# A change to a kernel

A Trainium2 kernel in Tile for eight cores. Each change is traced through the code before it is run; then its result is given, and at the end why.

## The inputs

From the reference program:

~~~python
D_MODEL = 1024
BATCH = 1
SEQ = 256
DEPTH = 2
GRID_W = 64
CTX_LEN = 256
HEAD_DIM = 64
ROPE_FREQS = HEAD_DIM // 4
ROPE_THETA = 10000.0
Q_BLOCK = 128
EPS = 1e-6
ATTN_SCALE = HEAD_DIM ** -0.5
FOURIER_GROUP_DIM = 64
FOURIER_GROUPS = (3 * D_MODEL // 8) // FOURIER_GROUP_DIM
FOURIER_WIDTH = FOURIER_GROUPS * FOURIER_GROUP_DIM
DIFF_HEADS = D_MODEL // 256
DIFF_QK_WIDTH = DIFF_HEADS * 2 * HEAD_DIM
DIFF_V_DIM = 2 * HEAD_DIM
DIFF_V_WIDTH = DIFF_HEADS * DIFF_V_DIM
GQA_Q_HEADS = D_MODEL // 128
GQA_GROUP = 4
GQA_KV_HEADS = GQA_Q_HEADS // GQA_GROUP
GQA_Q_WIDTH = GQA_Q_HEADS * HEAD_DIM
GQA_KV_WIDTH = GQA_KV_HEADS * HEAD_DIM
CONV_WIDTH = 3 * D_MODEL // 8
CONV_KERNEL = 31
N_BRANCHES = 4
D_FF = 4 * D_MODEL
N_MOD = 6
KV_SIZES = (DIFF_QK_WIDTH, DIFF_V_WIDTH, GQA_KV_WIDTH, GQA_KV_WIDTH)
REST_SIZES = (FOURIER_WIDTH, DIFF_QK_WIDTH, GQA_Q_WIDTH, 2 * CONV_WIDTH, N_BRANCHES * D_MODEL)
KV_COLS = sum(KV_SIZES)
IN_COLS = KV_COLS + sum(REST_SIZES)
~~~

The reference program's inputs, by name, type and shape, before any split over the cores:

~~~text
x: bfloat16 [1, 256, 1024]
c: bfloat16 [1, 1024]
ctx: bfloat16 [1, 256, 1024]
c_ctx: bfloat16 [1024]
w_mod: bfloat16 [2, 1024, 6144]
b_mod: bfloat16 [2, 6144]
g_pre_mix: bfloat16 [2, 1024]
g_post_mix: bfloat16 [2, 1024]
g_pre_mlp: bfloat16 [2, 1024]
g_post_mlp: bfloat16 [2, 1024]
w_in: bfloat16 [2, 1024, 7552]
q_norm: bfloat16 [2, 64]
k_norm: bfloat16 [2, 64]
diff_lambda: bfloat16 [2, 4, 64]
diff_subln: bfloat16 [2, 128]
conv_dw: bfloat16 [2, 31, 384]
conv_dw_bias: bfloat16 [2, 384]
conv_ln_g: bfloat16 [2, 384]
conv_ln_b: bfloat16 [2, 384]
w_br_fourier: bfloat16 [2, 384, 1024]
w_br_diff: bfloat16 [2, 512, 1024]
w_br_gqa: bfloat16 [2, 512, 1024]
w_br_conv: bfloat16 [2, 384, 1024]
w_out: bfloat16 [2, 1024, 1024]
w_ff1: bfloat16 [2, 1024, 4096]
w_ff2: bfloat16 [2, 4096, 1024]
~~~

## The kernel

This version passes the check below. Parts that the changes do not touch are left out, as marked.

~~~python
import contextlib
import math
import numpy as np
import ml_dtypes
from concourse import mybir
import concourse.bass as bass
BF = mybir.dt.bfloat16
H = mybir.dt.float16
F32 = mybir.dt.float32
A = mybir.ActivationFunctionType
ALU = mybir.AluOpType
AX = mybir.AxisListType
G8 = [list(range(8))]
ALLAX = ("core_a", "core_b", "hbm")
EPS = 1e-6
SCL = 64 ** -0.5
def input_shard_spec():
    return {
# ... lines 19 to 25 stand in the diff
        "w_br_diff": (None, None, ALLAX),
        "w_br_gqa": (None, None, ALLAX),
        "w_br_conv": (None, None, ALLAX),
        "conv_dw": (None, None, ALLAX),
        "conv_dw_bias": (None, ALLAX),
        "conv_ln_g": (None, ALLAX),
        "conv_ln_b": (None, ALLAX),
    }
def _bf(a):
    return np.ascontiguousarray(a, dtype=np.float32).astype(ml_dtypes.bfloat16)
def _consts():
    n = np.arange(256)
    ang = 2 * np.pi * np.outer(n, n) / 256
    cs256 = np.concatenate([np.cos(ang), np.sin(ang)], axis=1) / 16
    m = np.arange(64)
    a64 = 2 * np.pi * np.outer(m, m) / 64
    cs64 = np.concatenate([np.cos(a64), -np.sin(a64)], axis=1) / 8
    tok = np.arange(256)
    row, col = tok // 64, tok % 64
    inv = 10000.0 ** (-np.arange(16) / 16.0)
    d = np.arange(64)
    pos = np.where((d // 32)[:, None] == 0, row[None, :], col[None, :]).astype(np.float64)
    th = pos * inv[d % 16][:, None]
    cosT = np.concatenate([np.cos(th)] * 2, axis=0)
    sinT = np.concatenate([np.sin(th)] * 2, axis=0)
    P = np.zeros((128, 128))
# ... lines 52 to 59 left out
    cb = np.concatenate([np.eye(128), P, blk, np.ones((128, 128))], axis=1)
    return cs256.astype(np.float16), cs64.astype(np.float16), np.concatenate([cosT, sinT], axis=1).astype(np.float32), cb.astype(np.float16), _bf(np.eye(128))
def kernel(tc, ins, outs):
    nc = tc.nc
    nc.scalar.preload_act_table_set("natural_log_exp_and_others")
    pid = nc.partition_id()
    head = pid // 2
    half = pid % 2
    kvh = pid // 4
    fgrp = nc.vector.snap(pid) if False else None
    cs256_d, cs64_d, rope_d, cb_d, idb_d = [nc.inline_tensor(a, name=n) for a, n in zip(_consts(), ("cs256", "cs64", "rope", "cb", "idb"))]
    def dep(frm, to, sync=False):
        tc.add_manual_dep(
            frm.ins, to.ins.name,
# ... lines 74 to 76 left out
    with tc.tile_pool(name="w", bufs=1) as wp, tc.tile_pool(name="act", bufs=1) as ap_, \
            tc.tile_pool(name="tmp", bufs=2) as tp, tc.tile_pool(name="sm", bufs=4) as sp, \
            tc.tile_pool(name="psA", bufs=4, space=bass.MemoryType.PSUM) as psA, \
            tc.tile_pool(name="psB", bufs=2, space=bass.MemoryType.PSUM) as psB, \
            tc.tile_pool(name="psC", bufs=2, space=bass.MemoryType.PSUM) as psC, contextlib.ExitStack() as ctx_:
        last_mm = {}
        ctx_.enter_context(tc.manual_schedule(engines={mybir.EngineType.PE}))
        def group(key, ps, pairs):
            n = len(pairs)
            first = last = None
            for i, (l, r) in enumerate(pairs):
                last = nc.tensor.matmul(ps, l, r, start=(i == 0), stop=(i == n - 1))
                if first is None:
                    first = last
            if key is not None:
                if key in last_mm:
                    dep(first, last_mm[key])
                last_mm[key] = last
            return last
        uid = [0]
        def U(s):
            uid[0] += 1
            return f"{s}_{uid[0]}"
        def bankA(dt=F32, n=512):
            return psA.tile([128, n], dt, name=U("psA"), tag="A")
        def bankB(dt=F32, n=512):
            return psB.tile([128, n], dt, name=U("psB"), tag="B")
        def bankC(dt=F32, n=512):
            return psC.tile([128, n], dt, name=U("psC"), tag="C")
        eps_t = ap_.tile([128, 1], F32, name="eps_t")
        nc.vector.memset(eps_t[:], EPS)
        epsf = ap_.tile([128, 1], F32, name="epsf")
        nc.vector.memset(epsf[:], EPS / 256)
        one_t = ap_.tile([128, 1], F32, name="one_t")
        nc.vector.memset(one_t[:], 1.0)
        st1 = ap_.tile([128, 128], BF, name="st1")
        st2 = ap_.tile([128, 128], BF, name="st2")
        st3 = ap_.tile([128, 128], BF, name="st3")
# ... lines 115 to 117 left out
        cc_raw = ap_.tile([128, 2], BF, name="cc_raw")
        nc.sync.dma_start(out=cc_raw[:, 0:1], in_=ins["c"][0].rearrange("(p o) -> p o", o=1))
        nc.sync.dma_start(out=cc_raw[:, 1:2], in_=ins["c_ctx"][:].rearrange("(p o) -> p o", o=1))
        wm = [None, None]
        def load_wm(l, eng, split):
            t = wp.tile([128, 6144], BF, name=f"wm{l}", tag="wm")
            wm[l] = t
            r = []
            for a, b in split:
                r.append(eng.dma_start(out=t[:, a:b], in_=ins["w_mod"][l][:, a:b]))
            return r
        wmt = wp.tile([128, 6144], BF, name="wm0", tag="wm")
        wm[0] = wmt
        nc.sync.dma_start(out=wmt[:, 0:2048], in_=ins["w_mod"][0][:, 0:2048])
        xin = {}
        xin_all = wp.tile([128, 4, 1024], BF, name="xin_all", tag="w2")
        for s in ("x", "ctx"):
            for i in range(2):
                t = xin_all[:, len(xin), :]
                nc.sync.dma_start(out=t, in_=ins[s][0, i * 128:(i + 1) * 128, :])
                xin[s, i] = t
        identb = ap_.tile([128, 128], BF, name="identb")
        nc.scalar.dma_start(out=identb[:], in_=idb_d[:, :])
        nc.scalar.dma_start(out=st1[0:96, :], in_=ins["b_mod"].rearrange("l (c p) -> (l c) p", p=128))
        nc.scalar.dma_start(out=st1[96:112, :], in_=ins["g_pre_mix"].rearrange("l (c p) -> (l c) p", p=128))
        cb = ap_.tile([128, 4, 128], H, name="cb")
        nc.scalar.dma_start(out=cb[:], in_=cb_d[:, :].rearrange("p (a b) -> p a b", a=4))
        identf = ap_.tile([128, 128], F32, name="identf")
        nc.gpsimd.tensor_copy(identf[:], cb[:, 0, :])
        ident, rotP, blk, ones = [cb[:, i, :] for i in range(4)]
        for l in range(2):
            nc.gpsimd.dma_start(out=st3[64 + 32 * l:64 + 32 * l + 31, 0:48], in_=ins["conv_dw"][l])
            nc.gpsimd.dma_start(out=st3[64 + 32 * l:64 + 32 * l + 30, 64:112], in_=ins["conv_dw"][l, 1:31, :])
        nc.gpsimd.dma_start(out=st2[48:50, 0:64], in_=ins["q_norm"][:, :])
        nc.gpsimd.dma_start(out=st2[48:50, 64:128], in_=ins["k_norm"][:, :])
# ... lines 153 to 156 left out
        own = ap_.tile([64, 1024], BF, name="own")
        lvt = ap_.tile([128, 2, 4, 64], BF, name="lvt")
        def late_params():
            def ld(out, in_):
                dep(nc.gpsimd.dma_start(out=out, in_=in_), gate[0])
            ld(st2[52:54, 0:48], ins["conv_dw_bias"][:, :])
            ld(st2[54:56, 0:48], ins["conv_ln_g"][:, :])
            ld(st2[56:58, 0:48], ins["conv_ln_b"][:, :])
            ld(st2[50:52, :], ins["diff_subln"][:, :])
            ld(st2[0:16, :], ins["g_post_mix"].rearrange("l (c p) -> (l c) p", p=128))
            ld(st2[16:32, :], ins["g_pre_mlp"].rearrange("l (c p) -> (l c) p", p=128))
            ld(st2[32:48, :], ins["g_post_mlp"].rearrange("l (c p) -> (l c) p", p=128))
            ld(lvt[:].rearrange("p l a d -> p (l a d)"), ins["diff_lambda"].rearrange("l a d -> (l a d)").partition_broadcast(128))
            ld(own[0:32, :], ins["x"][0, bass.ds(pid * 32, 32), :])
            ld(own[32:64, :], ins["ctx"][0, bass.ds(pid * 32, 32), :])
        W = {}
        chain = []
        class Eng:
            def dma_start(self, out, in_):
                i = nc.sync.dma_start(out=out, in_=in_)
                if len(chain) >= depth[0]:
                    dep(i, chain[-depth[0]], sync=True)
                elif gate:
                    dep(i, gate[0], sync=False)
                if hold:
                    dep(i, hold[0], sync=True)
                    hold.clear()
                chain.append(i)
                return i
        gate, hold, depth = [], [], [4]
        ENG = Eng()
        def load_win(l, eng):
            wi = ins["w_in"][l]
            def ld(name, offs, width, total):
                t = wp.tile([128, 8, total], BF, name=f"{name}{l}", tag=name)
                W[name, l] = t
                for dst, o in offs:
                    eng.dma_start(out=t[:, :, dst:dst + width], in_=wi[:, bass.ds(o, width)].rearrange("(k p) f -> p k f", p=128))
                return t
            t3 = wp.tile([128, 8, 112], BF, name=f"wc{l}", tag="wc")
            W["wc", l] = t3
            nc.gpsimd.memset(t3[:, :, 48:64], 0.0)
            eng.dma_start(out=t3[:, :, 0:48], in_=wi[:, bass.ds(2688 + pid * 48, 48)].rearrange("(k p) f -> p k f", p=128))
            eng.dma_start(out=t3[:, :, 64:112], in_=wi[:, bass.ds(3072 + pid * 48, 48)].rearrange("(k p) f -> p k f", p=128))
            ld("wdk", [(0, head * 128)], 128, 128)
            if l == 0:
                eng.dma_start(out=rope[:], in_=rope_d[:, :].rearrange("p (a t) -> p a t", a=2))
            t = wp.tile([128, 8, 256], BF, name=f"wtok{l}", tag="wtok")
            W["wtok", l] = t
            eng.dma_start(out=t[:, :, 0:128], in_=wi[:, bass.ds(512 + head * 128, 128)].rearrange("(k p) f -> p k f", p=128))
            eng.dma_start(out=t[:, :, 128:192], in_=wi[:, bass.ds(1152 + kvh * 64, 64)].rearrange("(k p) f -> p k f", p=128))
            eng.dma_start(out=t[:, :, 192:256], in_=wi[:, bass.ds(1280 + (pid % 6) * 64, 64)].rearrange("(k p) f -> p k f", p=128))
            t2 = wp.tile([128, 8, 128], BF, name=f"wg{l}", tag="wg")
            W["wg", l] = t2
            eng.dma_start(out=t2[:, :, 64:128], in_=wi[:, bass.ds(1024 + kvh * 64, 64)].rearrange("(k p) f -> p k f", p=128))
            eng.dma_start(out=t2[:, :, 0:64], in_=wi[:, bass.ds(2176 + pid * 64, 64)].rearrange("(k p) f -> p k f", p=128))
            ld("wdq", [(0, 1664 + head * 128)], 128, 128)
        def load_wgt(l, eng):
            wi = ins["w_in"][l]
            t4 = wp.tile([128, 8, 4, 128], BF, name=f"wgt{l}", tag="wgt")
            W["wgt", l] = t4
            for b in range(4):
                eng.dma_start(out=t4[:, :, b, :], in_=wi[:, bass.ds(3456 + b * 1024 + pid * 128, 128)].rearrange("(k p) f -> p k f", p=128))
        def load_br(l, eng):
            t = wp.tile([128, 4, 128], BF, name=f"wbd{l}", tag="wbd")
            W["wbd", l] = t
            eng.dma_start(out=t[:], in_=ins["w_br_diff"][l].rearrange("(k p) f -> p k f", p=128))
            t = wp.tile([128, 8, 128], BF, name=f"wbgf{l}", tag="wbgf")
            W["wbgf", l] = t
            eng.dma_start(out=t[0:64, :, :], in_=ins["w_br_gqa"][l].rearrange("(k p) f -> p k f", p=64))
            eng.dma_start(out=t[64:128, 0:6, :], in_=ins["w_br_fourier"][l].rearrange("(k p) f -> p k f", p=64))
# ... lines 228 to 236 stand in the diff
            for k in range(0, 8, 4):
                eng.dma_start(out=t[:, k:k + 4, :], in_=ins["w_ff1"][l, k * 128:(k + 4) * 128, :].rearrange("(k p) f -> p k f", p=128))
            t = wp.tile([128, 4, 1024], BF, name=f"w2{l}", tag="w2")
            W["w2", l] = t
            for k in range(0, 4, 2):
                eng.dma_start(out=t[:, k:k + 2, :], in_=ins["w_ff2"][l, k * 128:(k + 2) * 128, :].rearrange("(k p) f -> p k f", p=128))
        def gather(src, dst, pattern, stream, xns=3500):
            with tc.collective(replica_groups=G8, shared_outs=[dst], sems=1, stream=stream) as cc:
                (recv,) = cc.sems
                inc = cc.remote_dma_broadcast_einops(dst, src, remote_sem=recv, repeat=pattern)
                cc.wait_inc(recv, inc, acquire=[dst], expected_ns=xns)
                return cc.last_trigger
        T_, mark = {}, {}
        start_ = contextlib.ExitStack()
        start_.enter_context(tc.manual_schedule(engines={mybir.EngineType.DVE, mybir.EngineType.Activation}))
        csil = ap_.tile([128, 2], H, name="csil")
        ce = ap_.tile([128, 2], F32, name="ce")
        cm = ap_.tile([128, 2], F32, name="cm")
        nc.vector.tensor_scalar(cm[:], cc_raw[:], -40.0, None, op0=ALU.max)
        nc.scalar.activation(ce[:], cm[:], A.Exp, scale=-1.0)
        nc.vector.tensor_scalar(ce[:], ce[:], 1.0, None, op0=ALU.add)
        nc.vector.reciprocal(ce[:], ce[:])
        nc.vector.tensor_tensor(csil[:], ce[:], cc_raw[:], op=ALU.mult)
        mods = [ap_.tile([128, 48, 2], F32, name=f"mods{l}") for l in range(2)]
        def mod_part(l, c0, c1, stream):
            n = c1 - c0
            ps = bankC()
            for c in range(c0, c1):
                nc.tensor.matmul(ps[:, 2 * (c - c0):2 * (c - c0) + 2], wm[l][:, c * 128:(c + 1) * 128], csil[:], start=True, stop=True)
# ... lines 266 to 268 left out
            trig = gather(src[:], dst[:], "R p f -> S p R f", stream, 3000)
            def fin():
                red = ap_.tile([128, 2 * n], F32, name=U("mred"))
                nc.vector.reduce_sum(red[:], dst[:].rearrange("p r f -> p f r"), axis=AX.X)
                nc.vector.tensor_tensor(mods[l][:, c0:c1, :], red[:].rearrange("p (c s) -> p c s", s=2), bmod[l][:, c0:c1].unsqueeze(2).to_broadcast([128, n, 2]), op=ALU.add)
            return trig, fin
        SH1, G1, GX1, SH2, G2, GX2 = {}, {}, {}, {}, {}, {}
        SI = {"x": 0, "ctx": 1}
        def mod_first(l):
            for s in ("x", "ctx"):
# ... lines 279 to 281 left out
                nc.vector.scalar_tensor_tensor(t[:], mods[l][:, 8:16, si], 1.0, gpm[l], op0=ALU.add, op1=ALU.mult)
                G1[l, s] = t[:]
        def mod_rest(l, streams=("x", "ctx")):
            for s in streams:
                si = SI[s]
                t = ap_.tile([128, 8], F32, name=f"GX1{l}{s}")
                nc.vector.tensor_tensor(t[:], mods[l][:, 16:24, si], gpo[l], op=ALU.mult)
                GX1[l, s] = t[:]
                SH2[l, s] = mods[l][:, 24:32, si]
                t = ap_.tile([128, 8], F32, name=f"G2{l}{s}")
                nc.vector.scalar_tensor_tensor(t[:], mods[l][:, 32:40, si], 1.0, gpl[l], op0=ALU.add, op1=ALU.mult)
                G2[l, s] = t[:]
                t = ap_.tile([128, 8], F32, name=f"GX2{l}{s}")
                nc.vector.tensor_tensor(t[:], mods[l][:, 40:48, si], gpol[l], op=ALU.mult)
                GX2[l, s] = t[:]
# ... lines 297 to 299 left out
        def to_cols(st, pv):
            ps = bankC(BF, 128)
            nc.tensor.transpose(ps[:], st[:], identb[:])
# ... lines 303 to 312 left out
        def x_tr(s):
            xps[s] = []
            for hf in range(2):
                ps = bankB(BF, 1024)
                xps[s].append(ps)
                for i in range(2):
                    for c in range(4):
                        nc.tensor.transpose(ps[:, c * 256 + i * 128:c * 256 + i * 128 + 128], xin[s, i][:, (4 * hf + c) * 128:(4 * hf + c + 1) * 128], identb[:])
        def x_sq(s, i):
            j = 2 * SI[s] + i
            junk = wp.tile([128, 1024], H, name=U("junk"), tag="wo")
            nc.scalar.activation(junk[:], xin[s, i], A.Square, accum_out=ssq[:, j:j + 1])
        def x_rms(s):
            si = SI[s]
            jj = slice(2 * si, 2 * si + 2)
            nc.scalar.activation(rst[:, jj], ssq[:, jj], A.Ln, scale=1.0 / 1024, bias=eps_t[:])
            nc.scalar.activation(rst[:, jj], rst[:, jj], A.Exp, scale=-0.5)
# ... lines 330 to 334 left out
        def x_rb(s):
            rb = bankC()
            key = U("rb")
            for i in range(2):
                group(key, rb[:, i * 128:i * 128 + 128], [(h_[:, i:i + 1].to_broadcast([128, 128]), ident) for h_ in T_["rhl", s]])
            rbs = tp.tile([128, 256], F32, name=U("rbs"), tag="rbs", bufs=1)
            nc.scalar.activation(rbs[:], rb[:, 0:256], A.Copy)
            T_["rbs", s] = rbs
            xnT[s] = wp.tile([128, 8, 256], F32, name=f"xnT{s}", tag="w1")
        def x_norm(s, hf):
            nc.vector.tensor_tensor(xnT[s][:, 4 * hf:4 * hf + 4, :], xps[s][hf][:].rearrange("p (c t) -> p c t", c=4), T_["rbs", s][:].unsqueeze(1).to_broadcast([128, 4, 256]), op=ALU.mult)
# ... lines 346 to 348 left out
        def conv_weights(l):
            t = cdg[l]
            base = 64 + 32 * l
            for p0 in (0, 64):
                nc.gpsimd.tensor_tensor(t[p0:p0 + 48, :, :], ident[p0:p0 + 48, p0:p0 + 48].unsqueeze(1).to_broadcast([48, 16, 48]),
                                        pv3[p0:p0 + 48, base:base + 32].rearrange("p (i two) -> p i two", two=2)[:, :, 0].unsqueeze(2).to_broadcast([48, 16, 48]), op=ALU.mult)
        to_cols(st3, pv3)
        def x_mod(s, hf):
            if hf == 0:
                hT[0, s] = ap_.tile([128, 8, 256], H, name=f"hT0{s}", tag=f"hT{s}")
            t = hT[0, s]
            for c in range(4 * hf, 4 * hf + 4):
                o = t[:, c, :]
                i_ = xnT[s][:, c, :]
                if c % 4 in ((3,) if hf == 0 else (0, 1, 2)):
                    nc.vector.tensor_scalar(o, i_, G1[0, s][:, c:c + 1], SH1[0, s][:, c:c + 1], op0=ALU.mult, op1=ALU.add)
                else:
                    nc.scalar.activation(o, i_, A.Identity, scale=G1[0, s][:, c:c + 1], bias=SH1[0, s][:, c:c + 1])
# ... lines 367 to 380 left out
        load_win(0, ENG)
        load_wgt(0, ENG)
        ENG.dma_start(out=cs256[:], in_=cs256_d[:, :].rearrange("(k p) f -> p k f", p=128))
        ENG.dma_start(out=cs64[:], in_=cs64_d[:, :])
        for k in range(2048, 6144, 2048):
            ENG.dma_start(out=wmt[:, k:k + 2048], in_=ins["w_mod"][0][:, k:k + 2048])
        xres = {}
# ... lines 388 to 408 left out
        def lambdas():
# ... lines 410 to 416 left out
            nc.scalar.activation(le[:], ls[:], A.Exp)
            for l in range(2):
                t = ap_.tile([128, 1], F32, name=f"nlam{l}")
                nc.gpsimd.tensor_tensor(t[:], le[:, 2 * l + 1:2 * l + 2], le[:, 2 * l:2 * l + 1], op=ALU.subtract)
                nc.gpsimd.tensor_scalar(t[:], t[:], -lam_init[l], None, op0=ALU.add)
                nlam.append(t)
        def residual():
            pso = bankC(BF, 512)
            for c in range(8):
                nc.tensor.transpose(pso[:, c * 64:(c + 1) * 64], own[:, c * 128:(c + 1) * 128], identb[0:64, 0:64])
            pov = pso[:].rearrange("p (c s t) -> p c s t", c=8, s=2)
            for si, s in enumerate(("x", "ctx")):
                t = ap_.tile([128, 8, 32], F32, name=f"xres0{s}")
                nc.vector.tensor_copy(t[:], pov[:, :, si, :])
                xres[s] = t
        def sig_in(in_, shape, tagp):
            m = tp.tile(shape, F32, name=U("sgm"), tag=tagp + "m", bufs=2 if tagp == "gt" else 1)
            nc.vector.tensor_scalar(m[:], in_, -40.0, None, op0=ALU.max)
            return m
        def sig_out(out, m, n):
            e = nc.scalar.activation(m[:], m[:], A.Exp, scale=-1.0)
            nc.scalar.activation(m[:], m[:], A.Ln, bias=one_t[0:n, :])
            nc.scalar.activation(out, m[:], A.Exp, scale=-1.0)
# ... lines 440 to 445 left out
        def kv_tiles(l):
            dk = ap_.tile([128, 512], H, name=f"dk{l}", tag="dk", bufs=2)
            gk = ap_.tile([64, 512], H, name=f"gk{l}", tag="gk", bufs=2)
            v = ap_.tile([128, 4, 192], H, name=f"v{l}", tag="v", bufs=2)
# ... lines 450 to 452 left out
        def p_dk(l, s):
            dk, gk, v = KV[l]
            ps = bankA()
            group(None, ps[:, 0:256], [(W["wdk", l][:, c, :], rhs(l, s, c)) for c in range(8)])
            if s == "ctx":
                nc.scalar.activation(dk[:, 256:512], ps[:, 0:256], A.Copy)
                return
            kb = tp.tile([128, 256], H, name=U("kb"), tag="kb")
            nc.scalar.activation(kb[:], ps[:, 0:256], A.Copy)
            T_["dk", l] = (ps, kb)
        def p_dk2(l):
            ps, kb = T_["dk", l]
            dk = KV[l][0]
            ps2 = bankC()
# ... lines 467 to 471 left out
            nc.vector.tensor_tensor(dk[:, 0:256], t1[:], t2[:], op=ALU.add)
        def p_tok(l, s, kvonly=False, mid=None, bank=None):
# ... lines 474 to 478 left out
            key = U("tok")
            for i in range(2):
                if i == 1 and mid is not None:
                    mid()
                group(key, pv[:, i, 0:nw], [(hT[l, s][:, c, i * 128:(i + 1) * 128], W["wtok", l][:, c, 0:nw]) for c in range(8)])
            nc.scalar.activation(v[:, t0:t0 + 2, :], pv[:, :, 0:192], A.Copy)
# ... lines 485 to 488 left out
        def p_wg(l, s):
            ps = bankA()
            qk = ps[:, 0:256]
            group(None, qk, [(W["wg", l][:, c, :], rhs(l, s, c)) for c in range(8)])
            sq = tp.tile([128, 256], H, name=U("gsq"), tag="gsq")
            nc.scalar.activation(sq[:], qk, A.Square, scale=1.0 / 16)
            a = None
            if s == "x":
                a = tp.tile([128, 256], H, name=U("ga"), tag="ga")
                nc.scalar.activation(a[:], qk, A.Identity, scale=qkn[l], bias=0.0)
            T_["wg", l, s] = (ps, sq, a)
        def p_wg2(l, s, kvonly=False):
            ps, sq, a = T_["wg", l, s]
            dk, gk, v = KV[l]
            qk = ps[:, 0:256]
            ps3 = bankC()
            nc.tensor.matmul(ps3[:, 0:256], blk, sq[:], start=True, stop=True)
            r = tp.tile([128, 256], F32, name=U("gr"), tag="gr")
            nc.scalar.activation(r[:], ps3[:, 0:256], A.Ln, scale=256.0 / 64, bias=eps_t[:])
            nc.scalar.activation(r[:], r[:], A.Exp, scale=-0.5)
# ... lines 509 to 515 left out
            else:
                ps2 = bankC()
# ... lines 518 to 522 left out
                nc.vector.tensor_tensor(t1[:], t1[:], t2[:], op=ALU.add)
# ... lines 524 to 526 left out
        def p_hq(l, s):
            hq = tp.tile([128, 8, 128], H, name=U("hq"), tag="hq", bufs=1)
            nc.vector.tensor_copy(hq[:], hT[l, s][:, :, bass.ds(half * 128, 128)])
            T_["hq", l, s] = hq
        def p_dq(l, s):
            hq = T_["hq", l, s]
            ps = bankA()
            group(None, ps[:, 0:128], [(W["wdq", l][:, c, :], hq[:, c, :]) for c in range(8)])
            if s == "ctx":
                dq = tp.tile([128, 128], H, name=U("dq"), tag="dq")
                nc.scalar.activation(dq[:], ps[:, 0:128], A.Copy, scale=-SCL)
                T_["dq", l, s] = dq
            else:
                qb = tp.tile([128, 128], H, name=U("qb"), tag="qb")
                nc.scalar.activation(qb[:], ps[:, 0:128], A.Copy)
                T_["dqp", l] = (ps, qb)
        def p_dq2(l):
            ps, qb = T_["dqp", l]
            dq = tp.tile([128, 128], H, name=U("dq"), tag="dq")
            ps2 = bankC()
# ... lines 547 to 551 left out
            nc.vector.tensor_tensor(dq[:], t1[:], t2[:], op=ALU.add)
            T_["dq", l, "x"] = dq
        YC = {}
        def c_glu(l, s):
            ps = bankA()
            g = ps[0:112, 0:256]
            group(None, g, [(W["wc", l][:, c, :], rhs(l, s, c)) for c in range(8)])
            sg = tp.tile([48, 256], F32, name=U("cvs"), tag="cvs", bufs=1)
# ... lines 560 to 577 left out
        def c_stat(l, s, after=None):
# ... lines 579 to 611 left out
        def c_out(l, s):
# ... lines 613 to 615 left out
            key = U("cb")
# ... lines 617 to 634 left out
        def warm(n):
            ps = bankB()
            for _ in range(n):
                nc.tensor.matmul(ps[:], ident, cb[:].rearrange("p a b -> p (a b)"), start=True, stop=True)
# ... lines 639 to 657 left out
        def softmax(ps, nk, mul=None, after=None):
# ... lines 659 to 662 left out
            e = nc.scalar.activation(p[:], ps, A.Exp, bias=mn[:], scale=-1.0, accum_out=sm[:])
# ... lines 664 to 666 left out
        def softmax2(p, sm, mul):
            nc.vector.reciprocal(sm[:], sm[:])
            dg = tp.tile([128, 128], H, name=U("dg"), tag="dg", bufs=4)
            if mul is None:
                nc.vector.tensor_scalar(dg[:], ident, sm[:], None, op0=ALU.mult)
            else:
                nc.vector.tensor_scalar(dg[:], ident, sm[:], mul, op0=ALU.mult, op1=ALU.mult)
# ... lines 674 to 676 left out
        def a_ds(l, s, after=None):
# ... lines 678 to 680 left out
            pss = [bankB() for _ in range(2)]
            for j in range(2):
                nc.tensor.matmul(pss[j][:, 0:nk], dq[64 * j:64 * j + 64, :], dk[64 * j:64 * j + 64, k0:k0 + nk], start=True, stop=True)
            T_["da", l, s] = [softmax(pss[j][:, 0:nk], nk, None if j == 0 else nlam[l][:], after) for j in range(2)]
        def a_gs(l, s, after=None):
# ... lines 686 to 688 left out
            pss = [bankA() for _ in range(2)]
            for i in range(2):
                nc.tensor.matmul(pss[i][:, 0:nk], gq[:, i * 128:(i + 1) * 128], gk[:, k0:k0 + nk], start=True, stop=True)
            T_["pT", l, s] = []
            for i in range(2):
                T_["pT", l, s].append(softmax(pss[i][:, 0:nk], nk, None, after))
# ... lines 695 to 698 left out
        def b_rot(l):
# ... lines 700 to 702 left out
            pr = bankC()
# ... lines 704 to 714 left out
            def two():
                nc.vector.tensor_tensor(q2[:], pr[:, 256:384], ropeh[:, 1, :], op=ALU.mult)
                nc.vector.tensor_tensor(q1[:], psq[:, 0:128], ropeh[:, 0, :], op=ALU.mult)
                nc.vector.tensor_tensor(dk[:, 0:256], t1[:], t2[:], op=ALU.add)
                nc.vector.tensor_tensor(dq[:], q1[:], q2[:], op=ALU.add)
            return one, two
        def b_wg2(l):
            ps, sq, a = T_["wg", l, X]
            dk, gk, v = KV[l]
            qk = ps[:, 0:256]
            pr = bankC()
            key = U("wg")
            group(key, pr[:, 0:256], [(blk, sq[:])])
            group(key, pr[:, 256:512], [(rotP, a[:])])
# ... lines 729 to 733 left out
            def act():
                nc.scalar.activation(r[:], pr[:, 0:256], A.Ln, scale=256.0 / 64, bias=eps_t[:])
                nc.scalar.activation(r[:], r[:], A.Exp, scale=-0.5)
            def dve():
                nc.vector.scalar_tensor_tensor(t1[:], qk, qkn[l], rope[:, 0, :], op0=ALU.mult, op1=ALU.mult)
                nc.vector.tensor_tensor(t2[:], pr[:, 256:512], rope[:, 1, :], op=ALU.mult)
                nc.vector.tensor_tensor(t1[:], t1[:], t2[:], op=ALU.add)
# ... lines 741 to 743 left out
        def b_kc(l):
            dk, gk, v = KV[l]
            ps = bankA()
            key = U("kc")
            group(key, ps[:, 0:256], [(W["wg", l][:, c, :], rhs(l, C, c)) for c in range(8)])
            sq = tp.tile([128, 256], H, name=U("gsq"), tag="gsq")
            nc.scalar.activation(sq[:], ps[:, 0:256], A.Square, scale=1.0 / 16)
            b_sc(l, 0)
            ps3 = bankC()
            nc.tensor.matmul(ps3[:, 0:256], blk, sq[:], start=True, stop=True)
            group(key, ps[:, 256:512], [(W["wdk", l][:, c, :], rhs(l, C, c)) for c in range(8)])
            r = tp.tile([128, 256], F32, name=U("gr"), tag="gr")
            nc.scalar.activation(r[:], ps3[:, 0:256], A.Ln, scale=256.0 / 64, bias=eps_t[:])
            nc.scalar.activation(r[:], r[:], A.Exp, scale=-0.5)
            nc.scalar.activation(dk[:, 256:512], ps[:, 256:512], A.Copy)
            nc.vector.scalar_tensor_tensor(gk[:, 256:512], ps[64:128, 0:256], qkn[l][64:128, :], r[64:128, :], op0=ALU.mult, op1=ALU.mult)
        def b_dn(l, s):
            o, osq = T_["do", l, s]
            y1 = y1_tile(l, s)
            pn = bankC()
            nc.tensor.matmul(pn[:, 0:128], ones, osq[:], start=True, stop=True)
            rr = tp.tile([128, 128], F32, name=U("orr"), tag="orr")
            nc.scalar.activation(rr[:], pn[:, 0:128], A.Ln, scale=1.0 / 128, bias=eps_t[:])
            nc.scalar.activation(rr[:], rr[:], A.Exp, scale=-0.5)
            return lambda: nc.vector.scalar_tensor_tensor(y1[:, 0:128], o, subl[l][:], rr[:], op0=ALU.mult, op1=ALU.mult)
        def b_cout(l, s):
            ab = T_["ab", l, s]
            yb = T_["yb", l, s][0]
            pb = bankC()
            key = U("cb")
            for k in range(2):
                for i in range(2):
                    group(key, pb[0:48, k * 256 + i * 128:k * 256 + i * 128 + 128],
                          [(ab[:, k, i:i + 1].to_broadcast([128, 48]), identf[:])])
            w = tp.tile([48, 256], F32, name=U("cw"), tag="cw", bufs=1)
            m = tp.tile([48, 256], F32, name=U("sgm"), tag="cv2m", bufs=1)
            s2 = tp.tile([48, 256], F32, name=U("cs2"), tag="cs2", bufs=1)
            T_["yc", l, s] = (w, s2)
            def dve(k):
# ... lines 783 to 785 left out
                else:
                    nc.vector.tensor_scalar(w[:], w[:], lng[l], lnb[l], op0=ALU.mult, op1=ALU.add)
                    nc.vector.tensor_scalar(m[:], w[:], -40.0, None, op0=ALU.max)
            def act(k):
                if k == 0:
                    nc.scalar.activation(m[:], m[:], A.Exp, scale=-1.0)
                elif k == 1:
                    nc.scalar.activation(m[:], m[:], A.Ln, bias=one_t[0:48, :])
                else:
                    nc.scalar.activation(s2[:], m[:], A.Exp, scale=-1.0)
            return dve, act
        def b_gt(l, s, i):
            if i == 0:
                T_["gT", l, s] = tp.tile([128, 4, 256], H, name=U("pT"), tag="pT", bufs=1)
            pT = T_["gT", l, s]
            p, g = T_["pTg", l, s][i]
            pt = bankC()
            key = U("gt")
            for t in range(4):
                group(key, pt[:, t * 128:(t + 1) * 128], [(p[:, t * 128:(t + 1) * 128], g[:])])
            o = pT[:, :, i * 128:(i + 1) * 128]
            i_ = pt[:].rearrange("p (t q) -> p t q", q=128)
            if i == 1:
                nc.vector.tensor_copy(o, i_)
            else:
                nc.scalar.activation(o, i_, A.Copy)
        def b_att(l, s):
# ... lines 813 to 815 left out
            gf = W["wbgf", l]
# ... lines 817 to 821 left out
            group(k1, z1[:, 256:512], [(W["wbd", l][:, h, :], d[:, 2 * h:2 * h + 2, 0:128]) for h in range(4)])
            group(k2, z2[:, 256:512], [(W["wbc", l][:, r, :], yc[:, r, :]) for r in range(8)])
            m1 = tp.tile([128, 512], H, name=U("m1"), tag="m1")
            m2 = tp.tile([128, 512], H, name=U("m2"), tag="m2", bufs=1)
            nc.vector.tensor_tensor(m2[:, 0:256], z2[:, 0:256], sg[:, 2, :], op=ALU.mult)
            nc.vector.tensor_tensor(m1[:], z1[:], sg[:, 0:2, :].rearrange("p b t -> p (b t)"), op=ALU.mult)
            nc.vector.tensor_tensor(m1[:, 0:256], m1[:, 0:256], m1[:, 256:512], op=ALU.add)
            nc.vector.tensor_tensor(m1[:, 0:256], m1[:, 0:256], m2[:, 0:256], op=ALU.add)
            nc.vector.tensor_tensor(m2[:, 256:512], z2[:, 256:512], sg[:, 3, :], op=ALU.mult)
            mg = tp.tile([128, 256], H, name=U("mg"), tag="mg")
            nc.vector.tensor_tensor(mg[:], m1[:, 0:256], m2[:, 256:512], op=ALU.add)
            T_["mg", l, s] = mg
        def b_sc(l, part):
            dk, gk, v = KV[l]
            dq, gq = T_["dq", l, X], T_["gq", l, X]
            if part == 0:
                T_["bs"] = [bankB(), bankB(), bankA(), bankA()]
                T_["bm"] = [sp.tile([128, 2], F32, name=U("mn2"), tag="mn2") for _ in range(4)]
            pss, mns = T_["bs"], T_["bm"]
# ... lines 841 to 843 left out
            for i in range(4):
                nc.tensor.matmul(pss[i][:, ks], lhs[i][0], lhs[i][1], start=True, stop=True)
            for i in range(4):
                nc.vector.tensor_reduce(mns[i][:, part:part + 1], pss[i][:, ks], axis=AX.X, op=ALU.min)
                if part == 1:
                    mn = sp.tile([128, 1], F32, name=U("mn"), tag="mn")
                    nc.vector.tensor_tensor(mn[:], mns[i][:, 0:1], mns[i][:, 1:2], op=ALU.min)
                    p = tp.tile([128, 512], H, name=U("p"), tag="p", bufs=4)
                    sm = sp.tile([128, 1], F32, name=U("sm"), tag="sm")
                    nc.scalar.activation(p[:], pss[i][:], A.Exp, bias=mn[:], scale=-1.0, accum_out=sm[:])
# ... lines 854 to 857 left out
        def a_dt(l, s):
            (p0, g0), (p1, g1) = T_["dag", l, s]
            nk = keys_of(s)[1]
            pt = bankC()
            key = U("dt")
            for t in range(nk // 128):
                group(key, pt[:, t * 128:(t + 1) * 128], [(p_[:, t * 128:(t + 1) * 128], g_[:]) for p_, g_ in ((p0, g0), (p1, g1))])
            aT = tp.tile([128, 512], H, name=U("aT"), tag="aT")
            nc.vector.tensor_copy(aT[:, 0:nk], pt[:, 0:nk])
            T_["aT", l, s] = aT
        def a_gt(l, s):
            nk = keys_of(s)[1]
            nt = nk // 128
            pT = tp.tile([128, 4, 256], H, name=U("pT"), tag="pT", bufs=1)
            pg = T_["pTg", l, s]
            for i in range(2):
                p, g = pg[i]
                pt = bankC()
                key = U("gt")
                for t in range(nt):
                    group(key, pt[:, t * 128:(t + 1) * 128], [(p[:, t * 128:(t + 1) * 128], g[:])])
                o = pT[:, 0:nt, i * 128:(i + 1) * 128]
                i_ = pt[:, 0:nk].rearrange("p (t q) -> p t q", q=128)
                if i == 0:
                    nc.vector.tensor_copy(o, i_)
                else:
                    nc.scalar.activation(o, i_, A.Copy)
            T_["gT", l, s] = pT
        def a_dv(l, s):
# ... lines 887 to 889 left out
            po = bankB()
            o = po[:, 0:128]
            group(None, o, [(v[:, t0 + t, 0:128], aT[:, t * 128:(t + 1) * 128]) for t in range(nk // 128)])
            osq = tp.tile([128, 128], BF, name=U("osq"), tag="osq")
            nc.scalar.activation(osq[:], o, A.Square)
            T_["do", l, s] = (o, osq)
        def a_gv(l, s):
# ... lines 897 to 900 left out
            po = bankB()
            group(None, po[0:64, 0:256], [(v[:, t0 + t, 128:192], pT[:, t, :]) for t in range(nk // 128)])
            nc.scalar.activation(y1[0:64, 128:384], po[0:64, 0:256], A.Copy)
        def a_dn(l, s):
            o, osq = T_["do", l, s]
            y1 = y1_tile(l, s)
            pn = bankC()
            nc.tensor.matmul(pn[:, 0:128], ones, osq[:], start=True, stop=True)
            rr = tp.tile([128, 128], F32, name=U("orr"), tag="orr")
            nc.scalar.activation(rr[:], pn[:, 0:128], A.Ln, scale=1.0 / 128, bias=eps_t[:])
            nc.scalar.activation(rr[:], rr[:], A.Exp, scale=-0.5)
            nc.vector.scalar_tensor_tensor(y1[:, 0:128], o, subl[l][:], rr[:], op0=ALU.mult, op1=ALU.mult)
        def y_ag(l, s):
            y1 = Y1[l, s]
            dst = tp.tile([128, 8, 384], H, name=U("y1d"), tag="y1d")
            gather(y1[:], dst[:], "R p f -> S p R f", s, 6000)
            YS[l, s] = dst
        SG = {}
        def gates(l, s, h, mid=None, clamp=True):
# ... lines 920 to 924 left out
            key = U("gt")
            for b in range(2):
                if b == 1 and mid is not None:
                    mid()
                group(key, ps[:, b * 256:(b + 1) * 256], [(W["wgt", l][:, c, b0 + b, :], rhs(l, s, c)) for c in range(8)])
# ... lines 930 to 932 left out
        def gates2(l, s, h, after=None):
# ... lines 934 to 937 left out
        def m_conv(l, s):
# ... lines 939 to 941 left out
            group(k2, z2[:, 256:512], [(W["wbc", l][:, r, :], yc[:, r, :]) for r in range(8)])
            T_["z2", l, s] = (z2, k2)
        def m_att(l, s):
# ... lines 945 to 948 left out
            gf = W["wbgf", l]
# ... lines 950 to 957 left out
            m2 = tp.tile([128, 512], H, name=U("m2"), tag="m2", bufs=1)
            nc.vector.tensor_tensor(m2[:], z2[:], sg[:, 2:4, :].rearrange("p b t -> p (b t)"), op=ALU.mult)
            nc.vector.tensor_tensor(m2[:, 0:256], m2[:, 0:256], m2[:, 256:512], op=ALU.add)
            group(k1, z1[:, 256:512], [(W["wbd", l][:, h, :], d[:, 2 * h:2 * h + 2, 0:128]) for h in range(4)])
            m1 = tp.tile([128, 512], H, name=U("m1"), tag="m1")
            nc.vector.tensor_tensor(m1[:], z1[:], sg[:, 0:2, :].rearrange("p b t -> p (b t)"), op=ALU.mult)
            nc.vector.tensor_tensor(m1[:, 0:256], m1[:, 0:256], m1[:, 256:512], op=ALU.add)
            mg = tp.tile([128, 256], H, name=U("mg"), tag="mg")
            nc.vector.tensor_tensor(mg[:], m1[:, 0:256], m2[:, 0:256], op=ALU.add)
            T_["mg", l, s] = mg
        def send(s, groups, mid=None):
            zs = [tp.tile([128, 8, 128], H, name=U("oz"), tag="rz", bufs=4) for _ in range(2)]
            T_["z", s] = zs
            with tc.collective(replica_groups=G8, shared_outs=[z[:] for z in zs], sems=2, stream=s) as cc:
                for hf in range(2):
                    if hf == 1 and mid is not None:
                        mid()
                    src = tp.tile([128, 8, 128], H, name=U("osrc"), tag="rsrc", bufs=4)
                    for k in range(2):
                        ps = bankA()
                        key = U("o")
                        for c in range(2):
                            group(key, ps[:, c * 256:(c + 1) * 256], groups(4 * hf + 2 * k + c))
                        out = src[:, :, 64 * k:64 * k + 64].rearrange("p s (c t) -> p c s t", c=2)
                        in_ = ps[:].rearrange("p (c s t) -> p c s t", c=2, s=8)
                        if k == 0:
                            nc.scalar.activation(out, in_, A.Copy)
                        else:
                            nc.vector.tensor_copy(out, in_)
                    inc = cc.remote_dma_broadcast_einops(zs[hf][:], src[:], remote_sem=cc.sems[hf], rearrange="R p S f -> S p R f")
                for hf in range(2):
                    cc.wait_inc(cc.sems[hf], inc, acquire=[zs[hf][:]], expected_ns=2500)
# ... lines 990 to 995 stand in the diff
            group(None, ps, [(ones, sq[:, c, :]) for c in range(8)])
            return ps
        def rstd(ps, eps):
            r = tp.tile([128, 32], F32, name=U("nr"), tag="nr")
# ... lines 1000 to 1011 stand in the diff
            t = tp.tile([128, 8, 32], F32, name=U("nt"), tag="nt")
            nc.vector.tensor_tensor(t[:], zz, bc(gx), op=ALU.mult)
            T_["xs", s] = (sq, t)
            T_["xsb", s] = ps
        def x_add(s, eps, last=False):
            sq, t = T_["xs", s]
            r = rstd(ssum(sq, T_["xsb", s][:, 256:288]), eps)
            nc.vector.tensor_tensor(t[:], t[:], r, op=ALU.mult)
            if last:
                xn = tp.tile([128, 8, 32], BF, name=U("xb"), tag="xb")
            else:
                xn = tp.tile([128, 8, 32], F32, name=U("xn"), tag="xn" + s)
            nc.vector.tensor_tensor(xn[:], t[:], xres[s][:], op=ALU.add)
            xres[s] = xn
            if not last:
                sq = tp.tile([128, 8, 32], BF, name=U("nsq"), tag="nsq")
                nc.scalar.activation(sq[:], xn[:], A.Square)
                T_["xs2", s] = sq
        def x_nrm(s, g, sh, mid=None):
            x = xres[s]
            t = tp.tile([128, 8, 32], F32, name=U("ht"), tag="nt")
            nc.vector.tensor_tensor(t[:], x[:], bc(g), op=ALU.mult)
            r = rstd(ssum(T_["xs2", s], T_["xsb", s][:, 288:320]), eps_t)
            if mid is not None:
                mid()
            nc.vector.tensor_tensor(t[:], t[:], r, op=ALU.mult)
            h = tp.tile([128, 8, 32], H, name=U("hsrc"), tag="hsrc")
            nc.vector.tensor_tensor(h[:], t[:], bc(sh), op=ALU.add)
            T_["h", s] = h
        def x_ag(s, name):
            h = T_["h", s]
            dst = ap_.tile([128, 8, 256], H, name=U(name), tag="hT" + s)
            gather(h[:], dst[:].rearrange("p c (r t) -> p c r t", t=32), "R p c t -> S p c R t", s, 3000)
            return dst
        def m_ff1(l, s, hf, mid=None):
            h = hT["m", l, s]
            if hf == 0:
                T_["ff", s] = tp.tile([128, 4, 256], H, name=U("ff"), tag="ff")
            f = T_["ff", s]
            q0 = 2 * hf
            ps = bankA()
            key = U("f1")
            for q in range(2):
                if q == 1 and mid is not None:
                    mid()
                group(key, ps[:, q * 256:(q + 1) * 256], [(W["w1", l][:, c, (q0 + q) * 128:(q0 + q + 1) * 128], h[:, c, :]) for c in range(8)])
            rl = tp.tile([128, 512], H, name=U("rl"), tag="rl")
            nc.scalar.activation(rl[:], ps[:], A.Relu, scale=0.25)
            nc.vector.tensor_tensor(f[:, q0:q0 + 2, :].rearrange("p q t -> p (q t)"), rl[:], rl[:], op=ALU.mult)
            return ps
        def m_ff2(l, s, mid=None):
            f = T_["ff", s]
            send(s, lambda c: [(W["w2", l][:, q, c * 128:(c + 1) * 128], f[:, q, :]) for q in range(4)], mid)
        X, C = "x", "ctx"
        kv_tiles(0)
        warm(7)
# ... lines 1068 to 1088 left out
        nc.vector.tensor_scalar(ropeh[:], rope[:, :, bass.ds(half * 128, 128)], -SCL, None, op0=ALU.mult)
# ... lines 1090 to 1124 left out
        load_br(0, ENG)
        load_ff(0, ENG)
        load_win(1, ENG)
        load_wm(1, ENG, [(0, 2048), (2048, 4096), (4096, 6144)])
# ... lines 1129 to 1141 left out
        m_out(0, X)
# ... lines 1143 to 1150 left out
        x_sum(X, GX1[0, X])
        gates(0, C, 1)
        x_add(X, eps_t)
# ... lines 1154 to 1158 left out
        m_out(0, C)
        m_ff1(0, X, 0)
        x_sum(C, GX1[0, C])
        _, fin = mod_part(1, 0, 48, "m")
        x_add(C, eps_t)
# ... lines 1164 to 1167 left out
        load_wgt(1, ENG)
        load_br(1, ENG)
# ... lines 1170 to 1173 left out
        x_sum(X, GX2[0, X])
        m_ff1(0, C, 1, lambda: x_add(X, epsf))
        x_nrm(X, G1[1, X], SH1[1, X])
        hT[1, X] = x_ag(X, "hT")
        m_ff2(0, C)
        kv_tiles(1)
        mid_ = contextlib.ExitStack()
        mid_.enter_context(tc.manual_schedule(engines={mybir.EngineType.DVE, mybir.EngineType.Activation}))
        p_hq(1, X)
        c_glu(1, X)
        p_dk(1, X)
        p_dq(1, X)
        p_wg(1, X)
        c_glu2(1, X)
        x_sum(C, GX2[0, C])
        dk_one, dk_two = b_rot(1)
        x_add(C, epsf)
        wg = []
        p_tok(1, X, False, lambda: wg.extend(b_wg2(1)))
        x_nrm(C, G1[1, C], SH1[1, C], dk_one)
        hT[1, C] = x_ag(C, "hT")
        dk_two()
        wg[0]()
        wg[1]()
        f_a(1, X)
# ... lines 1199 to 1204 stand in the diff
            f_b(1, X)
            b_kc(1)
            c_ln(1, X)
            b_sc(1, 1)
            p_tok(1, C, True, bank=bankC)
        gates(1, X, 1, early, clamp=False)
        a_s2(1, X)
        a_s3(1, X)
        a_dt(1, X)
        b_gt(1, X, 0)
        b_gt(1, X, 1)
        a_dv(1, X)
        co.extend(b_cout(1, X))
        dn = b_dn(1, X)
        a_gv(1, X)
        co[0](0)
        dn()
        y_ag(1, X)
        co[0](1)
        for k in range(3):
            co[1](k)
        g_clamp(1, X, 1)
        c_out2(1, X)
        gates2(1, X, 1)
        gates(1, X, 0)
# ... lines 1230 to 1255 stand in the diff
~~~

## The check

Each version is built for the chip and then run in the instruction-level simulator with its race detector on. The run must end, and the outputs must be finite and agree with the reference within bounds. A version can fail by a data race, a semaphore race, a deadlock, NaN or inf, wrong values, a read of memory that it has not written, or a refusal by the build. The simulator fills memory that was never written with NaN and refuses most reads of bytes that still belong to an earlier tile. Tile gives a tile its slot at its first write; tiles of one tag take their slots in the order in which the code first writes them, while other ready work may be reordered; a deadlock over slots is found when the kernel is built.

## Change 1, to the kernel above

~~~diff
--- before.py
+++ after.py
@@ -19,7 +19,6 @@
         "w_mod": (None, ALLAX, None),
         "c": (None, ALLAX),
         "c_ctx": (ALLAX,),
-        "w_out": (None, ALLAX, None),
         "w_ff1": (None, None, ALLAX),
         "w_ff2": (None, ALLAX, None),
         "w_br_fourier": (None, None, ALLAX),
@@ -228,9 +227,15 @@
             t = wp.tile([48, 8, 128], BF, name=f"wbc{l}", tag="wbc")
             W["wbc", l] = t
             eng.dma_start(out=t[:], in_=ins["w_br_conv"][l].rearrange("(k p) f -> p k f", p=48))
-            t = wp.tile([128, 1024], BF, name=f"wo{l}", tag="wo")
-            W["wo", l] = t
-            eng.dma_start(out=t[:], in_=ins["w_out"][l])
+            if l == 0:
+                t = wp.tile([128, 1024], BF, name=f"wo{l}", tag="wo")
+                W["wo", l] = t
+                eng.dma_start(out=t[:], in_=ins["w_out"][l, bass.ds(pid * 128, 128), :])
+        def load_wo(l, eng):
+            t = wp.tile([128, 8, 1024], BF, name=f"wof{l}", tag="wm")
+            W["wof", l] = t
+            for k in range(0, 8, 2):
+                eng.dma_start(out=t[:, k:k + 2, :], in_=ins["w_out"][l, k * 128:(k + 2) * 128, :].rearrange("(k p) f -> p k f", p=128))
         def load_ff(l, eng):
             t = wp.tile([128, 8, 512], BF, name=f"w1{l}", tag="w1")
             W["w1", l] = t
@@ -990,6 +995,49 @@
         def m_out(l, s):
             mg = T_["mg", l, s]
             send(s, lambda c: [(W["wo", l][:, c * 128:(c + 1) * 128], mg[:])])
+        def b_out(l, s):
+            mg = T_["mg", l, s]
+            me = tp.tile([128, 8, 32], H, name=U("me"), tag="me", bufs=1)
+            with tc.collective(replica_groups=G8, shared_outs=[me[:]], sems=1, stream=s) as cc:
+                inc = cc.remote_dma_broadcast_einops(me[:], mg[:].rearrange("p (s t) -> p s t", s=8), remote_sem=cc.sems[0], rearrange="R p S f -> S p R f")
+                cc.wait_inc(cc.sems[0], inc, acquire=[me[:]], expected_ns=2500)
+            ps = bankB()
+            w = W["wof", l]
+            key = U("wo")
+            for c in range(8):
+                group(key, ps[:, 32 * c:32 * c + 32], [(w[:, r, c * 128:(c + 1) * 128], me[:, r, :]) for r in range(8)])
+            T_["zp", s] = ps
+        def b_last(gx):
+            ps = bankB()
+            key = U("xs")
+            for hf in range(2):
+                z = T_["z", X][hf]
+                group(key, ps[:, 128 * hf:128 * hf + 128], [(ident, z[:, r, :]) for r in range(8)])
+            zz = ps[:, 0:256].rearrange("p (c t) -> p c t", c=8)
+            sq = tp.tile([128, 8, 32], BF, name=U("nsq"), tag="nsq")
+            nc.scalar.activation(sq[:], zz, A.Square)
+            t = tp.tile([128, 8, 32], H, name=U("lt"), tag="hsrc")
+            nc.vector.tensor_tensor(t[:], zz, bc(gx), op=ALU.mult)
+            pss = bankC()
+            group(None, pss[:, 0:1], [(sq[:, c, :].unsqueeze(1).to_broadcast([128, 4, 32]), ones[:, 0:1]) for c in range(8)])
+            pt = bankC()
+            to_tokens(pt, t, ident)
+            r = tp.tile([128, 1], F32, name=U("lr"), tag="lr")
+            nc.scalar.activation(r[:], pss[:, 0:1], A.Ln, scale=1.0 / 1024, bias=epsf[:])
+            nc.scalar.activation(r[:], r[:], A.Exp, scale=-0.5)
+            ob = tp.tile([128, 256], BF, name="ob", bufs=1)
+            nc.vector.scalar_tensor_tensor(ob[:], pt[:, 0:256], r[:], T_["xT"][:], op0=ALU.mult, op1=ALU.add)
+            return ob
+        def to_tokens(pt, t, idn):
+            for g in range(4):
+                for k in range(2):
+                    nc.tensor.matmul(pt[32 * g:32 * g + 32, 128 * k:128 * k + 128], t[:, 2 * g + k, :], idn, start=True, stop=True, tile_position=(0, 32 * g))
+        def b_xT():
+            pt = bankC()
+            to_tokens(pt, xres[X], identf[:])
+            t = tp.tile([128, 256], F32, name="xT", tag="xT", bufs=1)
+            nc.scalar.activation(t[:], pt[:, 0:256], A.Copy)
+            T_["xT"] = t
         def bc(v):
             return v.unsqueeze(2).to_broadcast([128, 8, 32])
         def ssum(sq, ps):
@@ -1000,12 +1048,15 @@
             nc.scalar.activation(r[:], ps, A.Ln, scale=1.0 / 1024, bias=eps[:])
             nc.scalar.activation(r[:], r[:], A.Exp, scale=-0.5)
             return r[:].unsqueeze(1).to_broadcast([128, 8, 32])
-        def x_sum(s, gx):
-            ps = bankB()
-            key = U("xs")
-            for hf in range(2):
-                z = T_["z", s][hf]
-                group(key, ps[:, 128 * hf:128 * hf + 128], [(ident, z[:, r, :]) for r in range(8)])
+        def x_sum(s, gx, summed=False):
+            if summed:
+                ps = T_["zp", s]
+            else:
+                ps = bankB()
+                key = U("xs")
+                for hf in range(2):
+                    z = T_["z", s][hf]
+                    group(key, ps[:, 128 * hf:128 * hf + 128], [(ident, z[:, r, :]) for r in range(8)])
             zz = ps[:, 0:256].rearrange("p (c t) -> p c t", c=8)
             sq = tp.tile([128, 8, 32], BF, name=U("nsq"), tag="nsq")
             nc.scalar.activation(sq[:], zz, A.Square)
@@ -1199,6 +1250,7 @@
         c_taps(1, X)
         hold.append(mark["taps"])
         load_ff(1, ENG)
+        load_wo(1, ENG)
         co = []
         def early():
             c_stat(1, X)
@@ -1230,26 +1282,21 @@
         gates2(1, X, 0)
         mid_.close()
         b_att(1, X)
-        m_out(1, X)
-        warm(6)
-        x_sum(X, GX1[1, X])
+        b_out(1, X)
+        x_sum(X, GX1[1, X], True)
         x_add(X, eps_t)
         warm(5)
         x_nrm(X, G2[1, X], SH2[1, X])
         hT["m", 1, X] = x_ag(X, "hm")
+        b_xT()
         warm(12)
         m_ff1(1, X, 0)
         m_ff1(1, X, 1)
         m_ff2(1, X)
-        x_sum(X, GX2[1, X])
-        x_add(X, epsf, last=True)
-        xb = xres[X]
-        ps = bankC(BF, 1024)
-        for c in range(8):
-            nc.tensor.transpose(ps[0:32, c * 128:(c + 1) * 128], xb[:, c, :], identb[:])
-        ob = tp.tile([32, 1024], BF, name="ob", bufs=1)
-        nc.vector.tensor_copy(ob[:, 0:512], ps[0:32, 0:512])
-        nc.scalar.activation(ob[:, 512:1024], ps[0:32, 512:1024], A.Copy)
-        od = wp.tile([32, 8, 1024], BF, name="od", tag="wm")
-        gather(ob[:], od[:], "R p f -> S p R f", "x")
-        nc.sync.dma_start(out=outs[0][0].rearrange("(r t) d -> t r d", t=32), in_=od[:])
+        ob = b_last(GX2[1, X])
+        od = wp.tile([128, 8, 256], BF, name="od", tag="wm")
+        for h in range(2):
+            gather(ob[64 * h:64 * h + 64, :], od[64 * h:64 * h + 64, :, :], "R p f -> S p R f", X)
+        ov = outs[0][0].rearrange("(r t) (g f) -> g t r f", t=32, g=4)
+        for g in range(4):
+            (nc.sync if g % 2 == 0 else nc.scalar).dma_start(out=ov[g], in_=od[32 * g:32 * g + 32, :, :])
~~~

### Trace

**Step 1. Hunks in order.**
- Spec: the `"w_out"` entry goes, so each core gets the whole `[2, 1024, 1024]` tensor.
- `load_br`: `wo` (tag `wo`) loads only for layer 0, rows `bass.ds(pid * 128, 128)`. New `load_wo`: `wof1 [128, 8, 1024]`, tag `wm`, four sync DMAs.
- New `b_out` (tile `me`, one collective with one semaphore, one B bank), `b_last` (one B bank, two C banks, tags `nsq`, `hsrc`, `lr`, `ob`), `to_tokens` (`tile_position=(0, 32*g)`), `b_xT` (one C bank, tag `xT`).
- `x_sum`: optional bank from `T_["zp", s]`.
- Call site: `load_wo(1, ENG)` after `load_ff(1, ENG)`.
- Tail: `m_out(1, X)` becomes `b_out`, `warm(6)` goes, the final transposes give way to `b_last`; two gathers fill `od [128, 8, 256]`; four output DMAs.

**Step 2. Does layer 0 still get its weight shard?** The old spec split dim 1 by eight, giving `[2, 128, 1024]`. Now the slice `pid * 128 .. +128` takes the same rows from the whole tensor. `m_out(0, ·)` reads `W["wo", 0]`, which the `if l == 0` branch writes. `W["wo", 1]` was read by `m_out(1, X)`, which is removed. No printed read of it is left.

**Step 3. Tag `wm`, one slot.** The first writes come in the order `wm0`, `wm1`, `wof1`, `od`. `wm1` is last read by the matmuls of `mod_part(1, 0, 48, "m")`, traced well before `load_wo(1, ENG)`. `wof1` needs 8·1024·2 = 16384 bytes. The old `od [32, 8, 1024]` also took 16384, so the slot does not grow. `od` waits for `b_out`'s matmuls, which precede it by a whole feed-forward. Could the sync queue lock up? `load_wo` chains on `chain[-depth[0]]`; ahead of it are the `w1` and `w2` loads, whose old tiles are last read by `m_ff1(0, C, 1)` and `m_ff2(0, C)`. All of these are earlier in program order on TensorE, so no cycle forms.

**Step 4. SBUF space.** `me` adds 512 bytes and `xT` 1024, `lr` is tiny. `ob` falls from 2048 to 512 and two `xb` buffers of 512 vanish. The total shrinks.

**Step 5. `b_out` data.** `mg [128, 256]` is viewed as `[128, 8, 32]`. The pattern `R p S f -> S p R f` is the one `send` uses: core S receives `me[p, R, t]`, features 128R+p for tokens 32S+t. `wof1[p, k, :]` is row 128k+p. For c = 0, r = 0..7 the group sums `w[:, r, 0:128].T @ me[:, r, :]`, columns 0..31; c = 4 lands at 128..159; c = 7 at 224..255. This equals the old sum over the cores' partial products, in the `p (c t)` layout that `x_sum` expects.

**Step 6. Accumulation bits in that bank.** Each c starts with `start=True`, which clears the bits over the whole bank. Per the Trainium skill's PSUM page, that clears bits and leaves data. Group c=0 is finished before c=1 starts, since matmuls complete in program order and `group(key, ...)` chains them. Later `ssum` writes 256:288 and 288:320 and leaves 0:256 intact.

**Step 7. B banks in the tail (two slots).** The sequence is `zp`, `warm(5)`, `warm(12)`, `b_last`. `zp` lives until `rstd` in `x_nrm` reads 288:320; `warm(5)` uses the other slot. `warm(12)` takes a freed slot and has no reader. Does removing `warm(6)` remove a needed wait? It wrote a bank nobody read; nothing depended on it.

**Step 8. `b_xT`.** `xres[X]` is the F32 tile of `x_add(X, eps_t)`, written before. For g=0,k=0, `lhsT` is `[128, 32]` and `identf` is `[128, 128]`, so the output is partitions 0..31, columns 0..127, `pt[t, j] = x[j, c=0, t]`. For g=3,k=1: partitions 96..127, columns 128..255, c=7. Both operands are F32; `b_cout` already pairs F32 with `identf`. Column position 32g equals the output's start partition, as required. All use row tile 0, so a conflict between different row tiles does not arise. All 128 partitions × 256 columns are written before `A.Copy` reads them.

**Step 9. `b_last`.** `z` sums as in `x_sum`. `sq` BF with `ones` H is a mix that `ssum` already uses. The stationary operand `[128, 4, 32]` with step 0 outside gives M = 128: partition 32·rep+t gets token t's sum, the right per-partition scalar for `pt`. Is a stationary operand with two free dims legal? Printed stationary operands are one-dimensional in the free axis, some with step 0; the engine's operand takes several step/count pairs, and no printed line refuses it. This stays a residual risk.

`scalar_tensor_tensor` has one PSUM input (`pt`), an SBUF scalar and SBUF `xT`, within the limit of one. `pss` and `pt` fill exactly the two C slots; `b_xT`'s bank was read long before. `t` in fp16 costs about 2^-11 relative; `z` is fp16 already. `epsf` matches the 0.25-squared feed-forward scale as the removed `x_add(X, epsf, last=True)` did. Gain then rstd commute, so the value is the same.

**Step 10. Output mapping.** `ob[32g+t, f]` is feature 256g+f of own token t. `od[32g+t, r, f]` holds core r's. `ov[g]` is `[32 t, 8 r, 256 f]`, token 32r+t, feature 256g+f. They agree. g = 0, 1 read half 0; g = 2, 3 read half 1, each after its own `wait_inc(..., acquire=[dst])`.

**Step 11. Two collectives back to back on stream `X`.** Can core A's second gather satisfy core B's first wait? Each call opens its own `tc.collective` with its own `sems=1`; destinations are disjoint partitions. How semaphores and ready signals are recycled within a stream lies in code not printed. The `me` tile is fresh with its own tag, so a remote write there meets no earlier tile. No failing interleaving follows from printed lines.

**Step 12. Weighing.** No certain fault appears. The riskiest accesses are the paired gathers into `od`, closed by per-call semaphores and `acquire=[dst]`, and the operand forms of steps 8 and 9, where a build refusal would come first if any did. The forecast is a pass.

Verdict before the run: it passes the check (chance of passing: 77 in 100).

### Result

The version was refused by the build.

~~~text
AssertionError: matmul: the stationary operand (lhsT) lowers to [[256, 128], [0, 4], [1, 32]], which must be a [K, M] pattern with exactly one free dimension (got 3 dims including the partition dim); slice or rearrange lhsT so its free dims merge (the compiler back end: "RHS AP can only have one free dimension")
~~~

## Trying a fix

The message refuses a stationary operand of pattern [[256, 128], [0, 4], [1, 32]]: 128 partitions, then two free dimensions, a step-0 repeat of 4 and 32 tokens. This is `sq[:, c, :].unsqueeze(1).to_broadcast([128, 4, 32])`, which the change adds in `b_last`. Step 9 met this form and left it as a residual risk. Steps 0 and 1 cannot merge. The repair still has to put each token's sum on partitions 32g+t for g = 0..3, because `r` scales all 128 partitions of `pt`. Four column-tile groups with the plain operand `sq[:, c, :]` supply that without a new tile. The stationary operands of `to_tokens` and `b_out` have one free dimension.

~~~diff
--- before.py
+++ after.py
@@ -1020,5 +1020,7 @@
             nc.vector.tensor_tensor(t[:], zz, bc(gx), op=ALU.mult)
             pss = bankC()
-            group(None, pss[:, 0:1], [(sq[:, c, :].unsqueeze(1).to_broadcast([128, 4, 32]), ones[:, 0:1]) for c in range(8)])
+            for g in range(4):
+                for c in range(8):
+                    nc.tensor.matmul(pss[32 * g:32 * g + 32, 0:1], sq[:, c, :], ones[:, 0:1], start=(c == 0), stop=(c == 7), tile_position=(0, 32 * g))
             pt = bankC()
             to_tokens(pt, t, ident)
~~~

Each stationary operand is now 128 by 32 with one free dimension. Each `start` clears bits only in the quadrant its output touches, and each quadrant's eight matmuls have just one, on the first, so no `start` clears an open sum, and all 128 rows of column 0 are written before `Ln` reads them. The column-tile form matches `to_tokens`. No space is added. The remaining risk is a fault the refusal hid elsewhere in the change, such as in the rest of `b_last`, the two half-partition gathers or the output DMAs. Chance of passing: 80 in 100.

The patched version passed the check.

The run confirms that plain `[128, 32]` stationary operands build and that the whole version passes; the patched version was not run on a chip. The patch cures the fault and adds no wait. It gives up only the broadcast: 32 matmuls of 32 output rows stand in place of 8 of 128. No other printed stationary operand needs mending. The half-partition gathers and output DMAs passed with it, though no run tested them alone.

## Why change 1 failed

The rule that decides the case comes from the message: a stationary operand must be a `[K, M]` pattern with exactly one free dimension. Two free dimensions merge into one when the outer step equals the inner step times the inner count, which a step of 0 cannot meet here. Before the change, `ssum` passed `ones` as the stationary operand and `sq[:, c, :]` as the moving one, and the final transposes needed no repeated operand.

On a chip. The build refuses this version, so no program exists and nothing reaches a chip.

The trace in hindsight. Step 9 went wrong. It asked "Is a stationary operand with two free dims legal?" and answered that "the engine's operand takes several step/count pairs, and no printed line refuses it". That took the absence of a refusal and a general encoding as permission, and kept the form only as a residual risk.

The same step had noted that printed stationary operands have one free dimension. `h_[:, i:i+1].to_broadcast([128, 128])` and `ab[:, k, i:i + 1].to_broadcast([128, 48])` have one of step 0, while a pattern with more, such as `d[:, 2 * h:2 * h + 2, 0:128]`, stands as the moving operand. That asymmetry was a warning, though no line printed before the run states the rule. Step 12 did say that a build refusal would come first if any did, but the forecast was a pass.

Steps 3 and 5 hold: the order of the `wm` tiles and the arithmetic of `b_out`. The patched version keeps both unchanged and passes.

To carry over. When a change adds a matmul whose stationary operand is a slice, a rearranged view or a broadcast with more than one free dimension, write out its step/count list and check that the free dimensions merge into one; a step of 0 outside a step of 1 does not.
